# A change to a kernel

A Trainium2 kernel in raw Bass. Each change is traced through the code before it is run; then its result is given, and at the end why.

## The inputs

From the reference program:

~~~python
D_MODEL = 1024
BATCH = 1
SEQ = 256
DEPTH = 2
MIX_WIDTH = D_MODEL
GDN_HEADS = 4
GDN_HEAD_DIM = 128
GDN_WIDTH = GDN_HEADS * GDN_HEAD_DIM
GDN_CONV = 4
GDN_CHUNK = 64
NSA_HEADS = 8
NSA_KV_HEADS = 2
NSA_HEAD_DIM = 64
NSA_WIDTH = NSA_HEADS * NSA_HEAD_DIM
NSA_KV_WIDTH = NSA_KV_HEADS * NSA_HEAD_DIM
CMP_LEN = 32
CMP_STRIDE = 16
CMP_HIDDEN = 2 * NSA_HEAD_DIM
SEL_BLOCK = 64
N_SELECT = 16
WINDOW = 512
Q_BLOCK = 128
ROPE_THETA = 500000.0
ROT_DIM = NSA_HEAD_DIM // 4
D_FF = 2816
N_ADA = 9
NORM_EPS = 1e-6
IN_SIZES = (3 * GDN_WIDTH, GDN_WIDTH, GDN_HEADS, GDN_HEADS,
            NSA_WIDTH, NSA_KV_WIDTH, NSA_KV_WIDTH, NSA_KV_WIDTH,
            NSA_KV_WIDTH, NSA_KV_WIDTH, NSA_KV_WIDTH, 3 * NSA_HEADS)
IN_WIDTH = sum(IN_SIZES)
DEPTH_2 = 1
MLA_HEADS = 8
QK_NOPE = 64
QK_ROPE = 32
V_DIM = 64
Q_LORA = 384
KV_LORA = 256
ROPE_BASE = 10000.0
MLA_OUT = MLA_HEADS * V_DIM
RWKV_HEADS = 8
RWKV_HEAD = 64
RWKV_DIM = RWKV_HEADS * RWKV_HEAD
DECAY_LORA = 64
N_DIR = 2
def setup_inputs(seed=0):
    out = dict(first_inputs(seed))
    for name, value in second_inputs(seed + 1).items():
        if name != "x":
            out[name + "_2"] = value
    return out
def setup_inputs(seed=0):
    import zlib
    import numpy as np
    out = dict(_drawn_inputs(seed))
    spreads = {}
    factors = {'gdn_norm_g': 4.202,
     'cmp_pe_k': 4.237,
     'nsa_norm_g': 3.153,
     'norm_mix_g_2': 3.089,
     'q_norm_g_2': 8.0,
     'kv_norm_g_2': 4.82,
     'k_k_2': 25.93,
     'k_a_2': 2.877,
     'lnx_g_2': 43.56,
     'lnx_b_2': 58.6,
     'gate_b_2': 24.249,
     'router_expert_b_2': 51.6,
     'norm_final_g_2': 7.913,
     'norm_ffn_g_2': 8.0,
     'router_group_b_2': 8.0}
    for name, (base, spread) in spreads.items():
        noise = np.random.default_rng([zlib.crc32(name.encode()), seed]).standard_normal(out[name].shape)
        drawn = base * np.exp(spread * noise) if base else spread * noise
        out[name] = __import__('jax').numpy.asarray(drawn.astype(out[name].dtype))
    for name, factor in factors.items():
        out[name] = (out[name] * factor).astype(out[name].dtype)
    return out
~~~

## The kernel

This version passes the check below. Parts that the changes do not touch are left out, as marked.

~~~python
from contextlib import ExitStack
import numpy as np
import concourse.bass as bass
from concourse import mybir
F32 = mybir.dt.float32
I32 = mybir.dt.int32
ALU = mybir.AluOpType
ACT = mybir.ActivationFunctionType
AX_X = mybir.AxisListType.X
P = 128
D = 1024
KT = D // P
T = 256
TT = T // P
DEPTH = 2
D_FF = 2816
FT = D_FF // P
GDN_H = 4
NSA_R = 4
# ... lines 20 to 26 stand in the diff
BIG = 1e30
RING = 12
CHUNK = 1024
ADA = 72
ADA_FRONT = 2 * KT
FFN = 3 * FT
MIX = 27
INV_LEVELS = 7
GATES_EARLY = 7
STREAM = {}
_at = 0
STREAM["ada"] = _at
_at += ADA_FRONT
for _l in range(DEPTH):
    for _name, _n in (("ffn0", FFN), ("mix", MIX), ("cmp", 8), ("mixout", 8), ("ffn1", FFN)):
# ... lines 42 to 51 stand in the diff
def pairs_before(call):
    return sum(n for _, _, n in ADA_CALLS[1:call]) // 2
def pairs_in_slot(call, s):
    return sum(len(range(s, n // 2, ADA_SLOTS)) for _, _, n in ADA_CALLS[1:call])
BY_DVE = (0, 4)
NORMS_SHIFTED = (0, 1, 2, 3, 4, 5)
NORMS_TO_H = (0, 1, 2, 3, 4, 5, 7, 8)
def h_tile_of(n, k):
    by_act = [t for t in range(KT) if t not in BY_DVE]
    earlier = [m for m in NORMS_TO_H if m < n]
    if n in NORMS_SHIFTED and k in by_act:
        return "h_tile_act", len(by_act) * len(earlier) + by_act.index(k) + 1
    before = sum(len(BY_DVE) if m in NORMS_SHIFTED else KT for m in earlier)
    return "h_tile_dve", before + (BY_DVE.index(k) if n in NORMS_SHIFTED else k) + 1
PARAMS = {}
# ... lines 67 to 77 left out
N_PARAMS = _at
CONSTS = {}
_at = 0
# ... lines 81 to 94 stand in the diff
    t = {}
    t["ident"] = (i == j)
    t["ones"] = np.ones((P, P))
# ... lines 98 to 106 left out
    for name, block in (("perm_nsa", 64), ("perm_mla", 32)):
        half = 8 if block == 64 else 16
# ... lines 109 to 119 left out
    t["half_pi"] = np.full((P, 1), np.pi / 2)
    t["one"] = np.ones((P, 1))
    q = np.arange(T).reshape(TT, P).T[:, :, None]
# ... lines 123 to 129 stand in the diff
            b = 1 << level
            m = (i // (2 * b) == j // (2 * b)) & (i // b % 2 == 0) & (j // b % 2 == 1)
            masks.append(m if direction == 0 else m.T)
# ... lines 133 to 138 left out
def pack(x):
    f = np.float32
    def col_tiles(w):
        k, n = w.shape
        return w.reshape(k // P, P, n // P, P).transpose(2, 1, 0, 3).reshape(n // P, P, k)
    stream = np.zeros((N_CHUNKS + DEPTH * ADA - ADA_FRONT, P, CHUNK), f)
    def put(at, chunks):
        stream[at:at + len(chunks)] = chunks
    def swiglu(at, gate, up, down):
        n = len(gate)
        g = np.array([0] + [2 + 3 * i for i in range(n - 1)])
        o = np.array([4 + 3 * i for i in range(n - 1)] + [3 * n - 1])
        stream[at + g], stream[at + g + 1], stream[at + o] = gate, up, down
# ... lines 152 to 155 left out
    for l in range(DEPTH):
# ... lines 157 to 162 left out
        cols = [w[:, 0:2048], w[:, 2056:2568][:, nsa_q]]
# ... lines 164 to 182 left out
    wa = np.concatenate([x["w_up_2"][0].reshape(P, 512), x["a_up_2"][0].reshape(P, 512)], 1)
    gu = np.concatenate([x["g_up_2"][0], np.zeros((P, 512), f)], 1)
    put(STREAM["up"], np.stack([wa, gu]))
# ... lines 186 to 193 stand in the diff
        return np.broadcast_to(np.ascontiguousarray(v).reshape(1, -1), (P, v.size))
    two = lambda v: np.concatenate([v, v], -1)
# ... lines 196 to 212 left out
    }
    params = np.concatenate([np.asarray(p[n], f).reshape(P, -1) for n in PARAMS], 1)
# ... lines 215 to 223 stand in the diff
        if name not in sems:
            sems[name] = ctx.enter_context(nc.semaphore(name))
        return sems[name]
    def sb(name, shape, dt=F32):
        return ctx.enter_context(nc.sbuf_tensor(name, shape, dt))
    ring = sb("ring", [P, RING, 8, P])
    par = sb("par", [P, N_PARAMS])
    cst = sb("cst", [P, N_CONSTS])
    xt = sb("xt", [P, KT, T])
    h = sb("h", [P, KT, T])
    sq = sb("sq", [P, KT, T])
# ... lines 235 to 239 left out
    cond = sb("cond", [P, KT])
    cos_t = sb("cos_t", [P, T])
    sin_t = sb("sin_t", [P, T])
# ... lines 243 to 249 stand in the diff
    mod_rows = arena[:, 20000:20512]
    cond_chunk = cond[:, :].unsqueeze(1).unsqueeze(3).broadcast_to((P, 2, KT, P))
    ps = ctx.enter_context(nc.psum_tensor("ps", [P, 8, 512], F32))
    def bank(b, *dims):
        v = ps[:, b, :]
        if len(dims) == 2:
            return v[:, 0:dims[0] * dims[1]].rearrange("p (a b) -> p a b", b=dims[1])
        if len(dims) == 3:
            return v[:, 0:dims[0] * dims[1] * dims[2]].rearrange("p (a b c) -> p a b c", b=dims[1], c=dims[2])
        return v[:, 0:dims[0]] if dims else v
    def const(name, *dims):
        at, n = CONSTS[name]
        v = cst[:, at:at + n]
        if len(dims) == 2:
            return v.rearrange("p (a b) -> p a b", b=dims[1])
        return v
    def param(name, at=0, n=None):
        first, width = PARAMS[name]
        return par[:, first + at:first + at + (width if n is None else n)]
    ident, ones, block_ones = const("ident"), const("ones"), const("block_ones")
    eps_c = const("eps")
# ... lines 271 to 276 stand in the diff
        def __init__(self, eng, name):
            self.eng, self.sem, self.n = eng, S(name), 0
        def __call__(self, ins):
            self.n += 1
            ins.then_inc(self.sem, 1)
            self.eng.wait_ge(self.sem, self.n)
    steps = {}
    def own(eng, name):
        if name not in steps:
            steps[name] = Steps(eng, name)
        return steps[name]
    def bc(v, n, axis=1):
        shape = list(v.shape)
        shape.insert(axis, n)
        return v.unsqueeze(axis).broadcast_to(tuple(shape))
    def setup_act(act):
        act.dma_start(par[:, :], params).then_inc(S("tables_loaded"), 16)
        act.dma_start(cst[:, 0:N_EARLY], consts[:, 0:N_EARLY]).then_inc(S("tables_loaded"), 16)
        act.dma_start(xt[:, :, :], x_t).then_inc(S("x_loaded"), 16)
# ... lines 296 to 305 left out
        own_dve = own(dve, "dve_step")
# ... lines 307 to 332 left out
    def stream_sp(sp):
        for s in range(RING):
            sp.dma_start(ring[:, s], weights[s].rearrange("p (k n) -> p k n", n=P)).then_inc(landed[s], 16)
        turns = N_CHUNKS // RING
        with sp.Fori(1, turns) as turn:
            for s in range(RING):
                sp.wait_ge(S("chunk_used"), RING * turn + (s + 1 - RING))
                sp.dma_start(ring[:, s], weights[bass.ds(RING * turn + s, 1)].rearrange("a p (k n) -> p (a k) n", n=P))\
                  .then_inc(landed[s], 16)
# ... lines 342 to 347 stand in the diff
            for g in range(4):
                i = STREAM["ada"] + 2 * k + g // 2
                if g % 2 == 0:
                    wait_chunk(pe, i)
                cols = chunk(i).rearrange("p a n -> p (a n)")[:, (g % 2) * 512:(g % 2 + 1) * 512]
                mm = pe.matmul(ps[32 * g:32 * g + 32, 7, :], cond[:, k:k + 1].broadcast_to((P, 32)), cols,
                               start=(k == 0), stop=(k == KT - 1))
                if g % 2 == 1:
                    mm.then_inc(S("chunk_used"), 1)
# ... lines 357 to 368 left out
        first = N_CHUNKS + 2 * pairs_before(call)
# ... lines 370 to 391 left out
    def ada_pair_dve(dve, call, q, turn=None):
        before = pairs_before(call)
        at = 0 if turn is None else turn
# ... lines 395 to 400 left out
        into = ada_acc[:, 2 * q:2 * q + 2] if turn is None else ada_acc[:, bass.ds(turn * (2 * ADA_SLOTS) + 2 * q, 2)]
        dve.tensor_reduce(into, ada_scaled.rearrange("p a k n -> p a n k"), AX_X, ALU.add).then_inc(S("ada_reduced"), 1)
    def mod_dve(dve, call):
        own_dve = own(dve, "dve_step")
        l, at, width = ADA_CALLS[call]
# ... lines 406 to 452 left out
        own_dve = own(dve, "dve_step")
# ... lines 454 to 469 left out
    def wait_h(eng, n, k=None):
# ... lines 471 to 476 left out
    def ffn_pe(pe, n, first, base, norm, ada_call=None):
        per = RING // 3
        def up(f, turn=0):
            gate, value, _ = ffN_CHUNKS(first, f, n)
            for half, i in enumerate((gate, value)):
                wait_chunk(pe, i, turn)
                for k in range(KT):
                    if f == 0 and half == 0:
                        wait_h(pe, norm, k)
                    mm = pe.matmul(bank(4 + f % 2, 2, T)[:, half], chunk(i)[:, k], h[:, k],
                                   start=(k == 0), stop=(k == KT - 1))
                mm.then_inc(S("chunk_used"), 1)
        def down(f, turn=0):
            i = ffN_CHUNKS(first, f, n)[2]
            wait_chunk(pe, i, turn)
            for k in range(KT):
                mm = pe.matmul(bank(k // 2, 2, T)[:, k % 2], chunk(i)[:, k], hidden[:, f % 2],
                               start=(f == 0 and k % 2 == 0), stop=(f == n - 1), skip_group_check=True)
                if f == n - 1 and k in (1, 3, 5):
                    mm.then_inc(S("down_bank"), 1)
            mm.then_inc(S("chunk_used"), 1)
        up(0)
        up(1)
        pe.wait_ge(S("hidden_ready"), base + 1)
        down(0)
        turns = (n - 2) // per
        with pe.Fori(0, turns) as turn:
            for s in range(1, per + 1):
                up(s + 1, turn)
                pe.wait_ge(S("hidden_ready"), turn * per + (base + s + 1))
                down(s, turn)
        for s in range(turns * per + 1, n - 1):
            up(s + 1)
            pe.wait_ge(S("hidden_ready"), base + s + 1)
            down(s)
        if ada_call is not None:
            ada_sums_pe(pe, ada_call)
        pe.wait_ge(S("hidden_ready"), base + n)
        down(n - 1)
    def ffn_act(act, n, first, base):
        def gate(f, turn=None):
            at = 0 if turn is None else turn
            act.wait_ge(S("chunk_used"), 6 * at + ffN_CHUNKS(first, f, n)[1] + 1)
            if f >= 2:
                act.wait_ge(S("hidden_ready"), 2 * at + (base + f - 1))
            act.activation(silu_gate[:, f % 2], bank(4 + f % 2, 2, T)[:, 0], ACT.Silu).then_inc(S("silu_ready"), 1)
        gate(0)
        gate(1)
# ... lines 525 to 546 stand in the diff
            product(f)
            for _ in range(front[f]):
                ada_pair_dve(dve, ada_call, q)
# ... lines 550 to 562 left out
        for b in range(4):
            if b < 3:
                dve.wait_ge(S("down_bank"), 3 * ffn_call + b + 1)
            else:
# ... lines 567 to 576 stand in the diff
        v = arena[:, at:at + n]
        names = "abcd"[:len(dims)]
        if len(dims) == 1:
            return v
        return v.rearrange(f"p ({' '.join(names)}) -> p {' '.join(names)}", **dict(zip(names[1:], dims[1:])))
# ... lines 582 to 584 left out
    def inv_pool(pool, call, direction, lt_ready):
        base = 2 * INV_LEVELS * call
        pool.wait_ge(S("consts_loaded"), 16)
        for level in range(INV_LEVELS):
            for b in range(2):
                if level == 0:
                    pool.wait_ge(S("lt_ready"), lt_ready - 1 + b)
                elif level == 1:
                    pool.wait_ge(S("x_updated"), base + b + 1)
# ... lines 594 to 597 left out
    def inv_pe(pe, call):
        base = 2 * INV_LEVELS * call
# ... lines 600 to 620 left out
    def inv_act(act, call):
        base = 2 * INV_LEVELS * call
# ... lines 623 to 627 left out
    def inv_dve(dve, call):
        base = 2 * INV_LEVELS * call
# ... lines 630 to 665 left out
        first = STREAM["mix", l]
# ... lines 667 to 694 left out
    def compress_pe(pe, l):
        first = STREAM["cmp", l]
        for n, win in enumerate((win_v, win_k)):
            pe.wait_ge(S("windows_ready"), 2 * l + n + 1)
            for c in range(4):
                wait_chunk(pe, first + 4 * n + c)
                for g in range(2):
                    half = slice(64 * g, 64 * g + 64)
# ... lines 703 to 716 left out
    def mix_act(act, l):
        first = STREAM["mix", l]
# ... lines 719 to 755 left out
        for g in range(2):
            half = slice(64 * g, 64 * g + 64)
# ... lines 758 to 760 left out
        own_dve = own(dve, "dve_step")
# ... lines 762 to 885 left out
        own_dve = own(dve, "dve_step")
# ... lines 887 to 898 left out
            own_dve(dve.tensor_tensor(beta_mask[:, c], bank(beta_b, 4, P), bc(const("strict"), 4), ALU.mult))
# ... lines 900 to 928 left out
        base = 16 * l
# ... lines 930 to 978 left out
        base = 16 * l
# ... lines 980 to 1013 left out
        own_dve = own(dve, "dve_step")
        base = 16 * l
# ... lines 1016 to 1033 left out
        causal = const("causal", TT, T)
# ... lines 1035 to 1069 left out
    def back_dve(dve, first, call, gate_col=None):
# ... lines 1071 to 1086 left out
        first = STREAM["mla"]
# ... lines 1088 to 1096 left out
        for n, (mean, tiles) in enumerate((("mean_q", range(0, 3)), ("mean_kv", range(3, 5)))):
            for k in tiles:
                mm = pe.matmul(bank(n, T), const(mean), sq[:, k], start=(k == tiles[0]), stop=(k == tiles[-1]))
        mm = pe.matmul(bank(3, T), const("perm_mla"), lat[:, 5], start=True, stop=True)
# ... lines 1101 to 1103 left out
        for name, at, parts, evac in (("uq", 0, 3, 6), ("ukv", 3, 2, 14)):
# ... lines 1105 to 1167 left out
        first = STREAM["mla"]
# ... lines 1169 to 1205 left out
        own_dve = own(dve, "dve_step")
# ... lines 1207 to 1270 left out
    def rwkv_pe(pe):
        first = STREAM["rwkv"]
# ... lines 1273 to 1291 left out
        up = STREAM["up"]
        wait_chunk(pe, up)
        for d in range(2):
# ... lines 1295 to 1315 left out
            for s in range(2):
# ... lines 1317 to 1349 left out
                for hd in range(8):
                    ct = hd // 2
                    cols = slice(ct * P, (ct + 1) * P)
# ... lines 1353 to 1374 left out
        first = STREAM["rwkv"]
# ... lines 1376 to 1427 left out
    def rwkv_dve(dve):
        own_dve = own(dve, "dve_step")
# ... lines 1430 to 1458 left out
        for d in range(2):
# ... lines 1460 to 1474 left out
            into = bonus if d == 0 else b_hat
# ... lines 1476 to 1530 left out
    def merge_pe(pe):
        first = STREAM["gate_late"]
        pe.wait_ge(S("head_std"), 3 * DEPTH + 3)
        for j in range(16 - GATES_EARLY):
# ... lines 1535 to 1538 left out
            mm.then_inc(S("chunk_used"), 1)
        pe.wait_ge(S("rwkv_out"), 1)
        for n, (name, src) in enumerate((("br_mla", o_mla), ("br_rwkv", yw))):
            for j in range(KT):
                i = STREAM[name] + j // 2
                pe.wait_ge(S("branch_evac"), max(KT * n + j - 3, 0))
# ... lines 1545 to 1548 left out
                mm.then_inc(S("branch_tile" if j % 2 == 0 else "chunk_used"), 1)
        pe.wait_ge(S("branch_evac"), 2 * KT)
        back_pe(pe, STREAM["out"], DEPTH, sq)
    def merge_act(act):
        for j in range(16 - GATES_EARLY):
            act.wait_ge(S("chunk_used"), STREAM["gate_late"] + j + 1)
            act.activation(gate_tile(GATES_EARLY + j), bank(j % 4, T), ACT.Sigmoid, bias=param("gate_b", GATES_EARLY + j, 1))\
               .then_inc(S("gate_evac"), 1)
    def merge_dve(dve):
        own_dve = own(dve, "dve_step")
        dve.wait_ge(S("gate_evac"), 16 - GATES_EARLY)
        for n, name in enumerate(("br_mla", "br_rwkv")):
            for j in range(KT):
                if j % 2 == 0:
                    dve.wait_ge(S("branch_tile"), 4 * n + j // 2 + 1)
                else:
                    dve.wait_ge(S("chunk_used"), STREAM[name] + j // 2 + 1)
                if n == 0:
                    dve.tensor_tensor(sq[:, j], bank(4 + j % 4, T), gate_tile(j), ALU.mult).then_inc(S("branch_evac"), 1)
                else:
# ... lines 1569 to 1615 stand in the diff
        def first_largest(values, n, top, eq, at, idx, hot):
            own_dve(dve.tensor_reduce(top, values, AX_X, ALU.max))
            own_dve(dve.tensor_tensor(eq, values, bc(top, n, axis=2), ALU.is_equal))
# ... lines 1619 to 1649 stand in the diff
            stream_sp(sp)
            for b in range(4):
                sp.wait_ge(S("x_ready"), 4 * (3 * DEPTH + 3) + b + 1)
                sp.dma_start(out[:, 2 * b:2 * b + 2], xt[:, 2 * b:2 * b + 2, :]).then_inc(S("out_stored"), 16)
            sp.wait_ge(S("out_stored"), 64)
        @block.tensor
        def _(pe):
# ... lines 1657 to 1673 left out
            mla_pe(pe)
            rwkv_pe(pe)
# ... lines 1676 to 1682 stand in the diff
            setup_act(act)
            for l in range(DEPTH):
# ... lines 1685 to 1696 left out
            mla_act(act)
            rwkv_act(act)
# ... lines 1699 to 1705 stand in the diff
            for l in range(DEPTH):
                ada_pool(pool, 2 * l + 1)
                inv_pool(pool, l, 0, gdn_lt(l) + 2)
                if l + 1 < DEPTH:
                    ada_pool(pool, 2 * l + 2)
# ... lines 1711 to 1716 stand in the diff
            for l in range(DEPTH):
                norm_dve(dve, 3 * l, mod_a[:, 0], mod[:, 0:KT], ada_call=0 if l == 0 else None)
                ffn_dve(dve, FT, STREAM["ffn0", l], 2 * l * FT, mod_g[:, 0], 2 * l, ada_call=2 * l + 1)
# ... lines 1720 to 1728 left out
            mla_dve(dve)
            rwkv_dve(dve)
# ... lines 1731 to 1744 stand in the diff
    build(nc, *args)
    r = run_bass_kernel_spmd(nc, [{f"in_{n}": packed[n] for n in names}], core_ids=[0])
    return np.ascontiguousarray(r.results[0]["out_t"].transpose(2, 1, 0)).reshape(1, T, D)
~~~

## The check

Each version is built for the chip and then run in the instruction-level simulator with its race detector on. The run must end, and the outputs must be finite and agree with the reference within bounds. A version can fail by a data race, a semaphore race, a deadlock, NaN or inf, wrong values, a read of memory that it has not written, or a refusal by the build. The simulator fills memory that was never written with NaN and refuses most reads of bytes that still belong to an earlier tile.

## Change 1, to the kernel above

~~~diff
--- before.py
+++ after.py
@@ -20,7 +20,9 @@
 CMP_LEN, CMP_STRIDE = 32, 16
 N_CMP = (T - CMP_LEN) // CMP_STRIDE + 1
 N_EXP, N_GRP, D_EXP = 32, 4, 256
-ET = N_EXP * D_EXP // P
+QUAD, SLOTS = 4, 32
+QUADS, OVER = N_EXP // QUAD, 4
+PIECES = 6
 EPS = 1e-6
 LNX_EPS = 64e-5
 KAPPA = float(np.exp(np.float32(-0.5)))
@@ -42,10 +44,13 @@
         STREAM[_name, _l] = _at
         _at += _n
 for _name, _n in (("mla", 6), ("uq", 3), ("ukv", 3), ("rwkv", 15), ("gate", GATES_EARLY), ("up", 2), ("gate_late", 16 - GATES_EARLY),
-                  ("br_mla", 4), ("br_rwkv", 4), ("out", 8), ("moe", 3 * ET)):
+                  ("br_mla", 4), ("br_rwkv", 4), ("out", 8)):
     STREAM[_name] = _at
     _at += _n
 N_CHUNKS = _at
+N_MOE = (QUADS - 1) * QUAD * PIECES
+MOE_ORDER = (("expert", 0), ("expert", 1), ("expert", 2), ("over", 0), ("expert", 3), ("expert", 4), ("over", 1),
+             ("expert", 5), ("over", 2), ("expert", 6), ("over", 3), ("expert", 7))
 ADA_CALLS = ((0, 0, ADA_FRONT), (0, ADA_FRONT, ADA - ADA_FRONT), (1, 0, ADA // 3), (1, ADA // 3, ADA - ADA // 3))
 ADA_PLANS = {1: ((2, 2), 8), 2: ((2, 1), 3), 3: ((2, 1), 7)}
 ADA_SLOTS = 3
@@ -81,14 +86,16 @@
 for _name, _n in (
     ("ident", P), ("ones", P), ("mean_d", P), ("inv_freq", 1), ("eps", 1), ("lnx_eps", 1), ("half_pi", 1), ("one", 1),
     ("mean_gdn", P), ("block_ones", P), ("block_mean", P),
-    ("mean_q", P), ("mean_kv", P), ("triu", P), ("cum_mask", P), ("strict", P), ("perm_nsa", P), ("perm_mla", P),
-    ("causal", TT * T), ("cmp_mask", TT * 16), ("iota", 36),
+    ("mean_q", P), ("mean_kv", P), ("triu", P), ("cum_mask", P), ("perm_nsa", P), ("perm_mla", P),
+    ("causal", TT * T), ("cmp_mask", TT * 16),
     ("inv_masks", 2 * INV_LEVELS * P), ("cos_mla", T), ("sin_mla", T), ("wkv_masks", 2 * 3 * P),
+    ("strict", P), ("iota", P), ("iota_p", 1), ("thresholds", T // SLOTS - 1),
 ):
     CONSTS[_name] = (_at, _n)
     _at += _n
 N_CONSTS = _at
 N_EARLY = CONSTS["mean_gdn"][0]
+N_TEMPS = CONSTS["strict"][0] - N_EARLY
 def constants():
     f = np.float32
     i, j = np.arange(P)[:, None], np.arange(P)[None, :]
@@ -123,7 +130,9 @@
     t["causal"] = np.where(np.arange(T)[None, None, :] <= q, 0.0, -BIG)
     end = np.arange(16) * CMP_STRIDE + CMP_LEN - 1
     t["cmp_mask"] = np.where((end <= q) & (np.arange(16) < N_CMP), 0.0, -BIG)
-    t["iota"] = np.broadcast_to(np.arange(36), (P, 36))
+    t["iota"] = np.broadcast_to(np.arange(P), (P, P))
+    t["iota_p"] = np.arange(P)[:, None]
+    t["thresholds"] = np.broadcast_to(SLOTS * np.arange(1, T // SLOTS), (P, T // SLOTS - 1))
     masks = []
     for direction in range(2):
         for level in range(INV_LEVELS):
@@ -186,8 +195,9 @@
     for name, w in (("br_mla", x["w_br_mla_2"][0]), ("br_rwkv", x["w_br_rwkv_2"][0])):
         put(STREAM[name], w.reshape(4, P, 4, 2, P).transpose(2, 1, 3, 0, 4).reshape(4, P, CHUNK))
     put(STREAM["out"], col_tiles(x["w_out_2"][0]))
-    experts = [np.concatenate([col_tiles(x[n][0, e]) for e in range(N_EXP)]) for n in ("w1_2", "w3_2")]
-    swiglu(STREAM["moe"], experts[0], experts[1], x["w2_2"][0].reshape(ET, P, D))
+    up = np.concatenate([x["w1_2"][0], x["w3_2"][0]], 2).reshape(N_EXP, KT, P, 2 * D_EXP).transpose(0, 2, 1, 3)
+    down = x["w2_2"][0].reshape(N_EXP, D_EXP // P, P, D).transpose(0, 2, 1, 3)
+    experts = np.concatenate([up.reshape(N_EXP * P, KT * 2 * D_EXP), down.reshape(N_EXP * P, -1)], 1).astype(f)
     def feat(v):
         return np.ascontiguousarray(v).reshape(-1, P).T
     def rows(v):
@@ -215,9 +225,9 @@
     assert params.shape == (P, N_PARAMS)
     x_t = x["x"].reshape(T, KT, P).transpose(2, 1, 0)
     pos = np.broadcast_to(x["positions"].reshape(1, T).astype(np.int32), (P, T))
-    return {"weights": stream, "params": params, "consts": constants(),
+    return {"weights": stream, "experts": np.ascontiguousarray(experts), "params": params, "consts": constants(),
             "x_t": np.ascontiguousarray(x_t), "pos": np.ascontiguousarray(pos)}
-def build(nc, weights, params, consts, x_t, pos, out):
+def build(nc, weights, experts, params, consts, x_t, pos, out):
     ctx = ExitStack()
     sems = {}
     def S(name):
@@ -243,7 +253,7 @@
     silu_gate = sb("silu_gate", [P, 2, T])
     hidden = sb("hidden", [P, 2, T])
     hid_raw = sb("hid_raw", [P, 2, T])
-    arena = sb("arena", [P, 23700])
+    arena = sb("arena", [P, QUAD * PIECES * CHUNK])
     ada_pair = arena[:, 0:6 * CHUNK].rearrange("p (s a k n) -> p s a k n", s=ADA_SLOTS, a=2, n=P)
     ada_scaled = arena[:, 6 * CHUNK:8 * CHUNK].rearrange("p (a k n) -> p a k n", a=2, n=P)
     ada_acc = arena[:, 8 * CHUNK:8 * CHUNK + (ADA - ADA_FRONT) * P].rearrange("p (j n) -> p j n", n=P)
@@ -271,6 +281,8 @@
     landed = [S(f"chunk_landed{i}") for i in range(RING)]
     def chunk(i):
         return ring[:, i % RING]
+    def flat_chunk(i):
+        return chunk(i).rearrange("p a n -> p (a n)")
     def wait_chunk(eng, i, turn=0):
         eng.wait_ge(landed[i % RING], 16 * (i // RING + 1) + 16 * turn)
     class Steps:
@@ -342,6 +354,13 @@
         for i in range(turns * RING, N_CHUNKS):
             sp.wait_ge(S("chunk_used"), i + 1 - RING)
             sp.dma_start(chunk(i), weights[i].rearrange("p (k n) -> p k n", n=P)).then_inc(landed[i % RING], 16)
+        with sp.Fori(0, QUADS - 1) as quad:
+            for i in range(QUAD * PIECES):
+                piece, e = i // QUAD, i % QUAD
+                sp.wait_ge(S("chunk_used"), quad * (QUAD * PIECES) + (N_CHUNKS + i + 1 - RING))
+                sp.dma_start(flat_chunk(N_CHUNKS + i),
+                             experts[bass.ds(quad * (QUAD * P) + (QUAD + e) * P, P), piece * CHUNK:(piece + 1) * CHUNK])\
+                  .then_inc(landed[(N_CHUNKS + i) % RING], 16)
     def ada_front_pe(pe):
         pe.wait_ge(S("cond_ready"), 1)
         for k in range(KT):
@@ -525,22 +544,14 @@
         with act.Fori(0, (n - 2) // 2) as turn:
             gate(2, turn)
             gate(3, turn)
-    def ffn_dve(dve, n, first, base, gate_col, ffn_call, weight=None, ada_call=None):
+    def ffn_dve(dve, n, first, base, gate_col, ffn_call, ada_call=None):
         def product(f, turn=None):
             at = 0 if turn is None else turn
             dve.wait_ge(S("silu_ready"), 2 * at + (base + f + 1))
             if f >= 2:
                 dve.wait_ge(S("chunk_used"), 6 * at + ffN_CHUNKS(first, f - 2, n)[2] + 1)
             up = bank(4 + f % 2, 2, T)[:, 1]
-            if weight is None:
-                dve.tensor_tensor(hidden[:, f % 2], silu_gate[:, f % 2], up, ALU.mult).then_inc(S("hidden_ready"), 1)
-                return
-            dve.tensor_tensor(hid_raw[:, f % 2], silu_gate[:, f % 2], up, ALU.mult).then_inc(S("hid_raw"), 1)
-            dve.wait_ge(S("hid_raw"), 2 * at + (f + 1))
-            w = weight[:, f // 2, :] if turn is None else weight[:, bass.ds(turn + f // 2, 1), :].rearrange("p a t -> p (a t)")
-            dve.tensor_tensor(hidden[:, f % 2], hid_raw[:, f % 2], w, ALU.mult).then_inc(S("hidden_ready"), 1)
-        if weight is not None:
-            dve.wait_ge(S("weight_rows"), N_EXP // 2)
+            dve.tensor_tensor(hidden[:, f % 2], silu_gate[:, f % 2], up, ALU.mult).then_inc(S("hidden_ready"), 1)
         front, turns = ((0, 0), 0) if ada_call is None else ADA_PLANS[ada_call]
         q = 0
         for f in range(2):
@@ -567,10 +578,7 @@
                 dve.wait_ge(S("chunk_used"), first + 3 * n)
             for k in (2 * b, 2 * b + 1):
                 into = bank(b, 2, T)[:, k % 2]
-                if gate_col is None:
-                    last = dve.tensor_tensor(xt[:, k], into, xt[:, k], ALU.add)
-                else:
-                    last = dve.scalar_tensor_tensor(xt[:, k], into, gate_col[:, k:k + 1], xt[:, k], ALU.mult, ALU.add)
+                last = dve.scalar_tensor_tensor(xt[:, k], into, gate_col[:, k:k + 1], xt[:, k], ALU.mult, ALU.add)
             last.then_inc(S("x_ready"), 1)
     def place(at, *dims):
         n = int(np.prod(dims))
@@ -1569,47 +1577,64 @@
                     own_dve(dve.tensor_tensor(mixed_part[:, j % 2], bank(4 + j % 4, T), gate_tile(KT + j), ALU.mult))
                     dve.tensor_tensor(sq[:, j], sq[:, j], mixed_part[:, j % 2], ALU.add).then_inc(S("branch_evac"), 1)
         back_dve(dve, STREAM["out"], DEPTH)
-    weight_rows = place(0, N_EXP, T)
-    logit_t = place(8192, T)
-    logits, shown = place(8448, TT, 36), place(8520, TT, 4)
-    g_eq, g_at, g_hot, g_pen = (place(8528 + 8 * n, TT, 4) for n in range(4))
-    e_masked, e_eq, e_at, e_hot1, e_hot2, e_weight = (place(8560 + 64 * n, TT, 32) for n in range(6))
-    g_max, g_idx, g_sum, m1, m2, e_idx, e_gap, e_exp, e_w1, e_w2 = (place(8944 + 2 * n, TT) for n in range(10))
-    weight_t = place(9000, T)
+    region = arena[:, :].rearrange("p (e n) -> p e n", e=QUAD)
+    REGION_FIRST = (16, 16, 32, 32)
+    def region_sem(piece):
+        return piece if piece < 2 else piece // 2 + 1
+    def late(at, *dims):
+        n = int(np.prod(dims))
+        assert at + n <= N_TEMPS
+        v = cst[:, N_EARLY + at:N_EARLY + at + n]
+        names = "abcd"[:len(dims)]
+        if len(dims) == 1:
+            return v
+        return v.rearrange(f"p ({' '.join(names)}) -> p {' '.join(names)}", **dict(zip(names[1:], dims[1:])))
+    logits, shown = late(0, TT, 36), late(72, TT, 4)
+    g_eq, g_at, g_hot, g_pen = (late(80 + 8 * n, TT, 4) for n in range(4))
+    e_masked, e_eq, e_at, hot, e_pos, e_pos_v, e_weight = (late(112 + 64 * n, TT, 32) for n in range(7))
+    e_hot, e_part = late(560, 2, TT, 32), late(688, 2, TT, 32)
+    g_max, g_idx, g_sum, m1, m2, e_idx, e_gap, e_exp, e_w1 = (late(816 + 2 * n, TT) for n in range(9))
+    e_w = late(836, 2, TT)
+    spare, spare_sum, spare_end = late(840, N_EXP, T // SLOTS - 1), late(1064, N_EXP), late(1096, N_EXP)
+    before, after = late(1128, QUAD * OVER, N_EXP), late(1640, QUAD * OVER)
+    row_f, row = late(1656, QUAD * OVER), late(1672, QUAD * OVER).bitcast(I32)
+    over_at, over_at_quad = late(1688, 2, TT), late(1692, OVER, 2, TT)
+    slot_hot, slot_w = late(1708, 2, TT, P), late(2220, 2, TT, P)
+    slot_part = late(2732, TT, P)
+    to_tok = late(2988, 2, T)
+    h_tok = sq[:, :, :].rearrange("p a t -> p (a t)").rearrange("p (t d) -> p t d", t=TT)
+    x_slot = h[:, 0:4, :].rearrange("p a (b s) -> p (a b) s", s=P)
+    y_slot = h[:, 4:8, :].rearrange("p a t -> p (a t)")
+    hid_slot, hid_feat = hidden[:, 0], hid_raw[:, 0].rearrange("p (a s) -> p a s", s=P)
+    LOGITS_DONE, H_TURNED, POS_DONE = 1, 1, 6
+    GROUP_ARG, HOT_READY, GAP_READY, ROWS_READY = 1, 2, 3, 4
+    H_TOK, GROUP_EXP, GAP_EXP = 4, 5, 6
     def route_pe(pe):
         for k in range(KT):
             wait_h(pe, 8, k)
-            mm = pe.matmul(ps[0:36, 0, 0:T], param("router_w", 36 * k, 36), h[:, k], start=(k == 0), stop=(k == KT - 1))
-        mm.then_inc(S("logits_done"), 1)
-        pe.wait_ge(S("logits_t"), 1)
+            for t in range(TT):
+                mm = pe.matmul(ps[:, t, 0:36], h[:, k, t * P:(t + 1) * P], param("router_w", 36 * k, 36), start=(k == 0), stop=(k == KT - 1))
+        mm.then_inc(S("route_by_pe"), 1)
         for t in range(TT):
-            mm = pe.transpose(bank(1, TT, 36)[:, t], logit_t[0:36, t * P:(t + 1) * P], ident[0:36, 0:36])
-        mm.then_inc(S("logits_turned"), 1)
-        pe.wait_ge(S("weights_ready"), 1)
+            for b in range(2):
+                for k in range(4):
+                    mm = pe.transpose(bank(4 + 2 * t + b, 4, P)[:, k], h[:, 4 * b + k, t * P:(t + 1) * P], ident)
+                mm.then_inc(S("route_by_pe"), 1)
+        pe.wait_ge(S("route_by_dve"), HOT_READY)
+        pe.matmul(ps[:, 2, 0:32], const("strict"), hot[:, 0], start=True, stop=True)
+        pe.matmul(ps[:, 2, 32:64], const("strict"), hot[:, 1], start=True, stop=False)
+        pe.matmul(ps[:, 2, 32:64], ones, hot[:, 0], start=False, stop=True)
         for t in range(TT):
-            mm = pe.transpose(ps[0:N_EXP, 2, t * P:(t + 1) * P], e_weight[:, t, :], ident)
-        mm.then_inc(S("weights_turned"), 1)
-        pe.wait_ge(S("weights_t"), 1)
-        for n in range(N_EXP // 2):
-            if n >= 4:
-                pe.wait_ge(S("weight_rows"), n - 3)
-            for e in range(2):
-                one_hot = ident[0:N_EXP, 2 * n + e:2 * n + e + 1].broadcast_to((N_EXP, P))
-                mm = pe.matmul(bank(4 + n % 4, 2, T)[:, e], one_hot, weight_t[0:N_EXP, :], start=True, stop=True)
-            mm.then_inc(S("weight_rows_done"), 1)
-        pe.wait_ge(S("weight_rows"), N_EXP // 2)
+            mm = pe.matmul(ps[:, 3, 0:32], ones, hot[:, t], start=(t == 0), stop=(t == TT - 1))
+        mm.then_inc(S("route_by_pe"), 1)
     def route_act(act):
-        act.wait_ge(S("logits_done"), 1)
-        act.activation(logit_t[0:36, :], ps[0:36, 0, 0:T], ACT.Copy).then_inc(S("logits_t"), 1)
-        act.wait_ge(S("group_arg"), 1)
-        act.activation(shown[:, :, :], shown[:, :, :], ACT.Exp).then_inc(S("group_exp"), 1)
-        act.wait_ge(S("gap_ready"), 1)
-        act.activation(e_exp, e_gap, ACT.Exp).then_inc(S("gap_exp"), 1)
-        act.wait_ge(S("weights_turned"), 1)
-        act.activation(weight_t[0:N_EXP, :], ps[0:N_EXP, 2, 0:T], ACT.Copy).then_inc(S("weights_t"), 1)
-        for n in range(N_EXP // 2):
-            act.wait_ge(S("weight_rows_done"), n + 1)
-            act.activation(weight_rows[:, 2 * n:2 * n + 2, :], bank(4 + n % 4, 2, T), ACT.Copy).then_inc(S("weight_rows"), 1)
+        for b in range(4):
+            act.wait_ge(S("route_by_pe"), H_TURNED + b + 1)
+            act.activation(h_tok[:, b // 2, (b % 2) * 512:(b % 2 + 1) * 512], bank(4 + b), ACT.Copy).then_inc(S("route_by_act"), 1)
+        act.wait_ge(S("route_by_dve"), GROUP_ARG)
+        act.activation(shown[:, :, :], shown[:, :, :], ACT.Exp).then_inc(S("route_by_act"), 1)
+        act.wait_ge(S("route_by_dve"), GAP_READY)
+        act.activation(e_exp, e_gap, ACT.Exp).then_inc(S("route_by_act"), 1)
     def route_dve(dve):
         own_dve = own(dve, "dve_step")
         iota = const("iota")
@@ -1619,31 +1644,227 @@
             own_dve(dve.scalar_tensor_tensor(at, eq, -1000.0, bc(iota[:, 0:n], TT), ALU.mult, ALU.add))
             own_dve(dve.tensor_reduce(idx, at, AX_X, ALU.min))
             own_dve(dve.tensor_tensor(hot, at, bc(idx, n, axis=2), ALU.is_equal))
-        dve.wait_ge(S("logits_turned"), 1)
-        own_dve(dve.tensor_tensor(logits[:, :, :], bank(1, TT, 36), bc(param("router_b"), TT), ALU.add))
-        groups, experts = logits[:, :, 0:N_GRP], logits[:, :, N_GRP:36]
+        dve.wait_ge(S("route_by_pe"), LOGITS_DONE)
+        own_dve(dve.tensor_tensor(logits[:, :, :], ps[:, 0:2, 0:36], bc(param("router_b"), TT), ALU.add))
+        groups, by_expert = logits[:, :, 0:N_GRP], logits[:, :, N_GRP:36]
         first_largest(groups, N_GRP, g_max, g_eq[:, :, :], g_at[:, :, :], g_idx, g_hot[:, :, :])
-        dve.tensor_tensor(shown[:, :, :], groups, bc(g_max, N_GRP, axis=2), ALU.subtract).then_inc(S("group_arg"), 1)
+        dve.tensor_tensor(shown[:, :, :], groups, bc(g_max, N_GRP, axis=2), ALU.subtract).then_inc(S("route_by_dve"), 1)
         own_dve(dve.tensor_scalar(g_pen[:, :, :], g_hot[:, :, :], 1.0, BIG, ALU.subtract, ALU.mult))
         per = N_EXP // N_GRP
         for t in range(TT):
-            last = dve.tensor_tensor(e_masked[:, t].rearrange("p (g e) -> p g e", e=per), experts[:, t].rearrange("p (g e) -> p g e", e=per),
+            last = dve.tensor_tensor(e_masked[:, t].rearrange("p (g e) -> p g e", e=per), by_expert[:, t].rearrange("p (g e) -> p g e", e=per),
                                      bc(g_pen[:, t], per, axis=2), ALU.add)
         own_dve(last)
-        first_largest(e_masked[:, :, :], N_EXP, m1, e_eq[:, :, :], e_at[:, :, :], e_idx, e_hot1[:, :, :])
-        own_dve(dve.scalar_tensor_tensor(e_masked[:, :, :], e_hot1[:, :, :], -BIG, e_masked[:, :, :], ALU.mult, ALU.add))
-        first_largest(e_masked[:, :, :], N_EXP, m2, e_eq[:, :, :], e_at[:, :, :], e_idx, e_hot2[:, :, :])
-        dve.tensor_tensor(e_gap, m2, m1, ALU.subtract).then_inc(S("gap_ready"), 1)
-        dve.wait_ge(S("group_exp"), 1)
+        first_largest(e_masked[:, :, :], N_EXP, m1, e_eq[:, :, :], e_at[:, :, :], e_idx, e_hot[:, 0])
+        own_dve(dve.scalar_tensor_tensor(e_masked[:, :, :], e_hot[:, 0], -BIG, e_masked[:, :, :], ALU.mult, ALU.add))
+        first_largest(e_masked[:, :, :], N_EXP, m2, e_eq[:, :, :], e_at[:, :, :], e_idx, e_hot[:, 1])
+        dve.tensor_tensor(hot[:, :, :], e_hot[:, 0], e_hot[:, 1], ALU.add).then_inc(S("route_by_dve"), 1)
+        dve.tensor_tensor(e_gap, m2, m1, ALU.subtract).then_inc(S("route_by_dve"), 1)
+        dve.wait_ge(S("route_by_dve"), HOT_READY)
+        dve.wait_ge(S("route_by_act"), GROUP_EXP)
         own_dve(dve.tensor_reduce(g_sum, shown[:, :, :], AX_X, ALU.add))
-        dve.wait_ge(S("gap_exp"), 1)
+        dve.wait_ge(S("route_by_act"), GAP_EXP)
         own_dve(dve.tensor_scalar(e_w1, e_exp, 1.0, None, ALU.add))
         own_dve(dve.tensor_tensor(e_w1, e_w1, g_sum, ALU.mult))
-        own_dve(dve.reciprocal(e_w1, e_w1))
-        own_dve(dve.tensor_tensor(e_w2, e_w1, e_exp, ALU.mult))
-        dve.tensor_tensor(e_hot1[:, :, :], e_hot1[:, :, :], bc(e_w1, N_EXP, axis=2), ALU.mult)
-        own_dve(dve.tensor_tensor(e_hot2[:, :, :], e_hot2[:, :, :], bc(e_w2, N_EXP, axis=2), ALU.mult))
-        dve.tensor_tensor(e_weight[:, :, :], e_hot1[:, :, :], e_hot2[:, :, :], ALU.add).then_inc(S("weights_ready"), 1)
+        own_dve(dve.reciprocal(e_w[:, 0], e_w1))
+        own_dve(dve.tensor_tensor(e_w[:, 1], e_w[:, 0], e_exp, ALU.mult))
+        own_dve(dve.tensor_tensor(e_part[:, :, :, :], e_hot[:, :, :, :], bc(e_w[:, :, :], N_EXP, axis=3), ALU.mult))
+        dve.tensor_tensor(e_weight[:, :, :], e_part[:, 0], e_part[:, 1], ALU.add)
+        dve.wait_ge(S("route_by_pe"), POS_DONE)
+        own_dve(dve.scalar_tensor_tensor(e_pos[:, :, :], bank(2, TT, N_EXP), 1.0, hot[:, :, :], ALU.add, ALU.mult))
+        slots_dve(dve, 0)
+        slots_dve(dve, 1)
+        own_dve(dve.tensor_tensor(spare[:, :, :], bc(ps[:, 3, 0:N_EXP], T // SLOTS - 1, axis=2), bc(const("thresholds"), N_EXP), ALU.is_gt))
+        own_dve(dve.tensor_reduce(spare_sum, spare[:, :, :], AX_X, ALU.add))
+        own_dve(dve.tensor_tensor_scan(spare_end, ones[:, 0:N_EXP], spare_sum, 0.0, ALU.mult, ALU.add))
+        own_dve(dve.tensor_tensor(before[:, :, :], bc(spare_end, QUAD * OVER), bc(iota[:, 0:QUAD * OVER], N_EXP, axis=2), ALU.is_le))
+        own_dve(dve.tensor_reduce(after, before[:, :, :], AX_X, ALU.add))
+        own_dve(dve.tensor_scalar(row_f, after, float(P), const("iota_p"), ALU.mult, ALU.add))
+        dve.tensor_copy(row, row_f).then_inc(S("route_by_dve"), 1)
+        own_dve(dve.tensor_tensor(spare_end, spare_end, spare_sum, ALU.subtract))
+        own_dve(dve.tensor_scalar(spare_end, spare_end, float(SLOTS), float(-SLOTS - 1), ALU.mult, ALU.add))
+        dve.tensor_tensor(e_pos_v[:, :, :], e_pos[:, :, :], bc(spare_end, TT), ALU.add)
+        own_dve(dve.tensor_scalar(e_eq[:, :, :], e_pos[:, :, :], SLOTS + 0.5, -1e6, ALU.is_lt, ALU.mult))
+        own_dve(dve.tensor_tensor(e_pos_v[:, :, :], e_pos_v[:, :, :], e_eq[:, :, :], ALU.add))
+        own_dve(dve.tensor_tensor(e_part[:, :, :, :], e_hot[:, :, :, :], bc(e_pos_v[:, :, :], 2), ALU.mult))
+        own_dve(dve.tensor_reduce(over_at[:, :, :], e_part[:, :, :, :], AX_X, ALU.add))
+        for j in range(OVER):
+            last = dve.tensor_scalar(over_at_quad[:, j], over_at[:, :, :], float(-P * j), None, ALU.add)
+        own_dve(last)
+    def slots_dve(dve, n):
+        own_dve = own(dve, "dve_step")
+        iota = const("iota")
+        kind, q = MOE_ORDER[n]
+        hot_n, w_n = slot_hot[:, n % 2], slot_w[:, n % 2]
+        if kind == "expert":
+            by_slot = lambda v: v.rearrange("p t (e s) -> p t e s", s=SLOTS)
+            mine = slice(QUAD * q, QUAD * (q + 1))
+            places = iota[:, 1:SLOTS + 1].unsqueeze(1).unsqueeze(1).broadcast_to((P, TT, QUAD, SLOTS))
+            own_dve(dve.tensor_tensor(by_slot(hot_n), bc(e_pos[:, :, mine], SLOTS, axis=3), places, ALU.is_equal))
+            dve.tensor_tensor(by_slot(w_n), by_slot(hot_n), bc(e_weight[:, :, mine], SLOTS, axis=3), ALU.mult).then_inc(S("slots_ready"), 1)
+            return
+        for t in range(TT):
+            first, second = over_at_quad[:, q, 0, t:t + 1], over_at_quad[:, q, 1, t:t + 1]
+            dve.tensor_scalar(hot_n[:, t], iota, first, None, ALU.is_equal)
+            dve.tensor_scalar(w_n[:, t], iota, first, e_w[:, 0, t:t + 1], ALU.is_equal, ALU.mult)
+            last = dve.tensor_scalar(slot_part[:, t], iota, second, e_w[:, 1, t:t + 1], ALU.is_equal, ALU.mult)
+        own_dve(last)
+        for t in range(TT):
+            dve.scalar_tensor_tensor(hot_n[:, t], iota, over_at_quad[:, q, 1, t:t + 1], hot_n[:, t], ALU.is_equal, ALU.add)
+        dve.tensor_tensor(w_n, w_n, slot_part[:, :, :], ALU.add).then_inc(S("slots_ready"), 1)
+    def in_region(n):
+        return MOE_ORDER[n][0] == "over" or MOE_ORDER[n][1] == 0
+    def expert_piece(n, piece, e):
+        kind, q = MOE_ORDER[n]
+        if in_region(n):
+            return region[:, e, piece * CHUNK:(piece + 1) * CHUNK]
+        return flat_chunk(N_CHUNKS + (q - 1) * QUAD * PIECES + piece * QUAD + e)
+    def wait_piece(pe, n, piece, e):
+        kind, q = MOE_ORDER[n]
+        if kind == "over":
+            pe.wait_ge(S(f"region_landed{e}"), REGION_FIRST[e] + 16 * (q + 1))
+        elif q == 0:
+            pe.wait_ge(S(f"region_landed{region_sem(piece)}"), REGION_FIRST[region_sem(piece)])
+        else:
+            wait_chunk(pe, N_CHUNKS + (q - 1) * QUAD * PIECES + piece * QUAD + e)
+    def region_count(n):
+        return sum(in_region(m) for m in range(n + 1))
+    def wait_up(eng, n):
+        if in_region(n):
+            eng.wait_ge(S("region_up"), region_count(n))
+        else:
+            eng.wait_ge(S("chunk_used"), N_CHUNKS + (MOE_ORDER[n][1] - 1) * QUAD * PIECES + 4 * QUAD)
+    def wait_down(eng, n):
+        if in_region(n):
+            eng.wait_ge(S("region_used"), region_count(n))
+        else:
+            eng.wait_ge(S("chunk_used"), N_CHUNKS + MOE_ORDER[n][1] * QUAD * PIECES)
+    def over_pool(pool):
+        pool.wait_ge(S("branch_evac"), 2 * KT)
+        for piece in range(PIECES):
+            pool.dma_start(region[:, :, piece * CHUNK:(piece + 1) * CHUNK],
+                           experts[0:QUAD * P, piece * CHUNK:(piece + 1) * CHUNK].rearrange("(e p) n -> p e n", p=P))\
+                .then_inc(S(f"region_landed{region_sem(piece)}"), 16)
+        pool.wait_ge(S("route_by_dve"), ROWS_READY)
+        for j in range(OVER):
+            pool.wait_ge(S("region_used"), j + 1)
+            for e in range(QUAD):
+                pool.indirect_dma_start(region[:, e, :], None, experts[:, :],
+                                        bass.IndirectOffsetOnAxis(ap=row[:, QUAD * j + e:QUAD * j + e + 1], axis=0),
+                                        bounds_check=N_EXP * P - 1, oob_is_err=False).then_inc(S(f"region_landed{e}"), 16)
+    def moe_pe(pe):
+        last = len(MOE_ORDER) - 1
+        def gather(n):
+            pe.wait_ge(S("slots_ready"), n + 1)
+            if n == 0:
+                pe.wait_ge(S("route_by_act"), H_TOK)
+            elif n >= 2:
+                pe.wait_ge(S("y_slot"), 2 * (n - 1))
+            for k in range(KT):
+                for t in range(TT):
+                    mm = pe.matmul(bank(6 + k // 4, 4, P)[:, k % 4], h_tok[:, t, k * P:(k + 1) * P], slot_hot[:, n % 2, t],
+                                   start=(t == 0), stop=(t == TT - 1))
+                if k % 4 == 3:
+                    mm.then_inc(S("gathered"), 1)
+        def up(n):
+            if n >= 1:
+                pe.wait_ge(S("to_tok"), n)
+            pe.wait_ge(S("x_slot"), 2 * (n + 1))
+            for k in range(KT):
+                for e in range(QUAD):
+                    if k % 2 == 0:
+                        wait_piece(pe, n, k // 2, e)
+                    cols = slice((k % 2) * 512, (k % 2 + 1) * 512)
+                    mm = pe.matmul(ps[32 * e:32 * e + 32, 4, :], x_slot[:, k, SLOTS * e:SLOTS * (e + 1)], expert_piece(n, k // 2, e)[:, cols],
+                                   start=(k == 0), stop=(k == KT - 1))
+                    if k % 2 == 1 and not in_region(n):
+                        mm.then_inc(S("chunk_used"), 1)
+            if in_region(n):
+                mm.then_inc(S("region_up"), 1)
+        def turn(n):
+            pe.wait_ge(S("hidden_ready"), 4 * FT + n + 1)
+            if n >= 1:
+                pe.wait_ge(S("hid_feat"), n)
+            for j in range(2):
+                mm = pe.transpose(ps[:, 5, j * P:(j + 1) * P], hid_slot[:, j * P:(j + 1) * P], ident)
+            mm.then_inc(S("hid_turned"), 1)
+            for t in range(TT):
+                mm = pe.transpose(ps[:, 4, t * P:(t + 1) * P], slot_w[:, n % 2, t], ident)
+            mm.then_inc(S("w_turned"), 1)
+        def down(n):
+            pe.wait_ge(S("hid_feat"), n + 1)
+            if n < last:
+                pe.wait_ge(S("x_slot"), 2 * (n + 2))
+            for j in range(2):
+                for half in range(2):
+                    for e in range(QUAD):
+                        if half == 0:
+                            wait_piece(pe, n, 4 + j, e)
+                        mm = pe.matmul(ps[32 * e:32 * e + 32, 6 + half, :], hid_feat[:, j, SLOTS * e:SLOTS * (e + 1)],
+                                       expert_piece(n, 4 + j, e)[:, half * 512:(half + 1) * 512], start=(j == 0), stop=(j == 1))
+                        if half == 1 and not in_region(n):
+                            mm.then_inc(S("chunk_used"), 1)
+                    if j == 1 and half == 0:
+                        mm.then_inc(S("y_half"), 1)
+            if in_region(n):
+                mm.then_inc(S("region_used"), 1)
+        def combine(n):
+            pe.wait_ge(S("to_tok"), n + 1)
+            pe.wait_ge(S("y_slot"), 2 * (n + 1))
+            for k in range(KT):
+                mm = pe.matmul(bank(k // 2, 2, T)[:, k % 2], y_slot[:, k * P:(k + 1) * P], to_tok[:, n % 2],
+                               start=(n == 0 and k % 2 == 0), stop=(n == last), skip_group_check=True)
+                if n == last and k % 2 == 1:
+                    mm.then_inc(S("down_bank"), 1)
+        gather(0)
+        for n in range(last + 1):
+            up(n)
+            if n < last:
+                gather(n + 1)
+            turn(n)
+            if n >= 1:
+                combine(n - 1)
+            down(n)
+        combine(last)
+    def moe_act(act):
+        last = len(MOE_ORDER) - 1
+        def x_evac(n):
+            act.wait_ge(S("gathered"), 2 * n + 1)
+            act.activation(x_slot[:, 0:4], bank(6, 4, P), ACT.Copy).then_inc(S("x_slot"), 1)
+        x_evac(0)
+        for n in range(last + 1):
+            wait_up(act, n)
+            if n >= 1:
+                act.wait_ge(S("hidden_ready"), 4 * FT + n)
+            act.activation(silu_gate[:, 0], ps[:, 4, 0:T], ACT.Silu).then_inc(S("silu_ready"), 1)
+            if n < last:
+                x_evac(n + 1)
+            act.wait_ge(S("hid_turned"), n + 1)
+            act.activation(hid_feat, bank(5, 4, P)[:, 0:2], ACT.Copy).then_inc(S("hid_feat"), 1)
+            act.wait_ge(S("y_half"), n + 1)
+            act.activation(y_slot[:, 0:512], bank(6), ACT.Copy).then_inc(S("y_slot"), 1)
+    def moe_dve(dve):
+        last = len(MOE_ORDER) - 1
+        def x_evac(n):
+            dve.wait_ge(S("gathered"), 2 * n + 2)
+            dve.tensor_copy(x_slot[:, 4:8], bank(7, 4, P)).then_inc(S("x_slot"), 1)
+        x_evac(0)
+        for n in range(last + 1):
+            dve.wait_ge(S("silu_ready"), 4 * FT + n + 1)
+            if n >= 1:
+                dve.wait_ge(S("hid_turned"), n)
+            dve.tensor_tensor(hid_slot, silu_gate[:, 0], ps[:, 4, T:2 * T], ALU.mult).then_inc(S("hidden_ready"), 1)
+            if n < last:
+                x_evac(n + 1)
+            dve.wait_ge(S("w_turned"), n + 1)
+            dve.tensor_copy(to_tok[:, n % 2], ps[:, 4, 0:T]).then_inc(S("to_tok"), 1)
+            if n + 2 <= last:
+                slots_dve(dve, n + 2)
+            wait_down(dve, n)
+            dve.tensor_copy(y_slot[:, 512:1024], bank(7)).then_inc(S("y_slot"), 1)
+        for b in range(4):
+            dve.wait_ge(S("down_bank"), 3 * 4 + b + 1)
+            dve.tensor_tensor(xt[:, 2 * b:2 * b + 2, :], bank(b, 2, T), xt[:, 2 * b:2 * b + 2, :], ALU.add).then_inc(S("x_ready"), 1)
     with nc.Block() as block:
         @block.sync
         def _(sp):
@@ -1676,7 +1897,7 @@
             merge_pe(pe)
             norm_pe(pe, 8)
             route_pe(pe)
-            ffn_pe(pe, ET, STREAM["moe"], 4 * FT, 8)
+            moe_pe(pe)
             norm_pe(pe, 9)
         @block.scalar
         def _(act):
@@ -1699,7 +1920,7 @@
             merge_act(act)
             norm_act(act, 8)
             route_act(act)
-            ffn_act(act, ET, STREAM["moe"], 4 * FT)
+            moe_act(act)
             norm_act(act, 9)
         @block.gpsimd
         def _(pool):
@@ -1711,6 +1932,7 @@
             for d in range(2):
                 for s in range(2):
                     inv_pool(pool, wkv_call(d, s), d, 2 * wkv_call(d, s) + 2)
+            over_pool(pool)
         @block.vector
         def _(dve):
             setup_dve(dve)
@@ -1731,14 +1953,14 @@
             merge_dve(dve)
             norm_dve(dve, 8, param("norm_ffn_g"))
             route_dve(dve)
-            ffn_dve(dve, ET, STREAM["moe"], 4 * FT, None, 4, weight_rows)
+            moe_dve(dve)
             norm_dve(dve, 9, param("norm_final_g"), into=xt)
 def kernel(**inputs):
     import concourse.bacc as bacc
     from concourse.bass_utils import run_bass_kernel_spmd
     packed = pack({k: np.asarray(v) for k, v in inputs.items()})
     nc = bacc.Bacc("TRN2", target_bir_lowering=False, num_devices=1)
-    names = ("weights", "params", "consts", "x_t", "pos")
+    names = ("weights", "experts", "params", "consts", "x_t", "pos")
     args = [nc.dram_tensor(f"in_{n}", packed[n].shape, mybir.dt.from_np(packed[n].dtype), kind="ExternalInput").ap()
             for n in names]
     args.append(nc.dram_tensor("out_t", (P, KT, T), F32, kind="ExternalOutput").ap())
~~~

### Trace

**Step 1. The hunks in order.**
- Constants: `ET` goes. `QUAD, SLOTS = 4, 32`, `QUADS, OVER = 8, 4` and `PIECES = 6` arrive.
- Stream: "moe" leaves it, so `N_CHUNKS` shrinks. `MOE_ORDER` has 12 entries.
- `CONSTS`: "strict" and a wider "iota" move to the end, with `iota_p` and `thresholds` new. `N_TEMPS` is the span from mean_gdn to strict.
- `pack`: a new DRAM input `experts`, 4096 x 6144.
- `arena` grows to 24576 words. `flat_chunk` is new.
- `stream_sp`: a second `Fori` fills the ring from `experts`.
- `ffn_dve`: the `weight` and `gate_col is None` paths go.
- Routing: `late` temporaries lie over used constants, `route_by_*` semaphores, banks 0-7.
- `slots_dve`, `over_pool` and `moe_pe/act/dve`: banks 0-7, `region` = arena, `x_slot`/`y_slot` in `h`, `h_tok` in `sq`.
- Callers and `names` follow.

**Step 2. Space and overlaps.** Do the `late` tiles fit and stay disjoint? The span is 9·128 + 512 + 32 + 1792 + 512 + 768 = 4768 words. The offsets run 0, 72, 80..112, 112+64·7=560, 688, 816, 834 (next 836), 840, 1064, 1096, 1128, 1640, 1656, 1672, 1688, 1692, 1708, 2220, 2732, 2988, 3500. Each starts at or after its predecessor's end. For SBUF, arena grows by 3504 bytes and `cst` by 400. The full total cannot be formed, because `par` and lines 235-239 are left out, so this remains a residual risk.

**Step 3. Overwritten constants.** Does anything still read them? The first late write is `logits`, after `route_by_pe` reaches 1, hence after norm 8. Later code uses `ident`, `ones`, "strict", "iota", `iota_p` and `thresholds`, all outside the span. The norm constants `mean_d` and `eps` come before `N_EARLY`. GDN, MLA and RWKV readers precede the merge, whose results feed norm 8. Closed by the position of "strict" at the end.

**Step 4. The ring.** Slot of `N_CHUNKS + i` over `quad`: each trip adds 24, a multiple of 12, so slots are stable. The wait for i=0, quad=0 is `N_CHUNKS + 1 - 12`, the use of the slot's former chunk. Consumption order: `up` increments at odd k per e, giving piece·4+e for 0..15; `down` increments at half 1 for 16..23. That equals the load order. For expert 7 the last index is N_CHUNKS+167, which is `quad`=6, i=23; its row block is 6·512+(4+3)·128 = 3968, ending at 4096. In bounds. `wait_down` for q=7 needs N_CHUNKS+168, which is exact.

**Step 5. Layout of `experts`.** Piece p<4 holds k=2p and 2p+1, each 512 columns (w1 | w3), as `cols` reads them. Pieces 4 and 5 hold w2 rows j·128+p, matching `hid_feat[:, j]`. Agrees.

**Step 6. Region loads.** Can the load at `branch_evac` 16 overwrite live arena data? The sixteenth increment is on the last DVE op that reads `mixed_part`; the gate tiles are read before it, and `o_mla` and `yw` are read by matmuls whose results DVE has already consumed. `back_pe` reads `sq`. Nothing printed reads arena afterwards. The semaphores get 16, 16, 32, 32 from six pieces, equal to `REGION_FIRST`, so the shared ones are awaited in full.

Indirect loads: j=0 waits `region_used` 1 (end of expert 0's `down`); j=3 waits 4 (over 2). The over q wait is FIRST+16(q+1). No earlier gather remains in flight on that semaphore, since PE awaited it before incrementing `region_used`. The Trainium skill's DMA page says only the full count means all data landed, and these waits are for full counts.

**Step 7. Spare blocks.** `spare_sum` counts thresholds 32..224 below the expert's count. The inclusive scan gives ends; `before` counts ends ≤ v, so `after` is the expert owning block v, or 32 beyond the total. Row 4096+p then fails `bounds_check` and the earlier finite region data stays; those slots have zero inputs and weights. With 512 assignments and at most 256 per expert, the extra blocks number at most 15, so 16 suffice. e_pos=33 maps to start·32+0. Non-overflow gets −1e6 and matches no iota value. "strict"'s definition is left out; either triangle gives distinct positions within a token tile, and tile 1 adds the `ones` count.

**Step 8. Route counters.** PE: logits 1, four transpose groups 2-5, positions 6. ACT waits H_TURNED+b+1 = 2..5, then gives 4 copies, 5 and 6. DVE: shown 1, hot 2, gap 3, row 4. All match the names. Each part of `sq` is overwritten only after its own group of transposes, later on PE than `back_pe`'s reads. Could `dve.tensor_tensor(e_weight...)`, without its own step, be read early? `own_dve` on `e_pos` follows it, and its wait precedes `slots_dve`.

**Step 9. Banks in the first trips.** `gather(0)` writes banks 6 and 7 after H_TOK 4. `up(0)` waits x_slot 2 and writes bank 4. `gather(1)` reuses 6 and 7, already evacuated by that wait. `turn(0)` waits hidden_ready 4·FT+1, so both ACT's gate read and DVE's value read of bank 4 are over before the weight transposes land there. `down(0)` waits x_slot 4, then writes 6 and 7. `y_half` lets ACT read bank 6 while PE is in bank 7. `up(1)` waits to_tok 1.

**Step 10. Middle and last trips.** n=5: `gather(6)` waits y_slot 10, the pair of down(4). `turn(5)` waits hid_feat 5 before bank 5. `combine(4)` precedes `down(5)`, so y_slot's rewrite is behind its reader. to_tok[1] of n=5 was last read by combine(3), before turn(5). `slots_dve(7)` follows w_turned 6, after gather(5) and turn(5) read that half. n=11 skips gather; `combine(11)` waits y_slot 24. `down_bank` goes 13..16, matching 12+b+1.

**Step 11. Accumulation bits.** `up` starts once per quadrant of bank 4 at k=0; the PSUM page makes groups in different quadrants independent. `combine` starts only at n=0, even k; odd k finds cleared bits and overwrites. Banks 0-3 receive no other `start` after routing.

**Step 12. Cycles.** Can engines wait in a circle? `gather(n+1)` needs slots from DVE's trip n−1 and y(n−1). DVE's trip n needs silu(n), then gathered(n+1), then w_turned(n), which is PE's own order. ACT takes silu, x, hid_feat and y in that order too. Pool needs region_used only from earlier downs. No cycle.

**Step 13. Operands.** DVE ops have at most one PSUM input; `by_slot` patterns have three free dimensions; pointer scalars are all fp32; Pool touches no PSUM.

**Step 14. Weighing.** No fault is established. The riskiest new access is the indirect load over `region`, closed by `pool.wait_ge(S("region_used"), j + 1)`. The residual risks are the unseen SBUF total and unseen norm scratch. The forecast is that it passes.

Verdict before the run: it passes the check (chance of passing: 77 in 100).

### Result

The version passed the check. It also gave the right result on a Trainium2 chip.

## Why change 1 passed

A near version failed with a data race:

~~~text
PsumBankConflict: PSUM bank conflict (core 0): Activation READ(ps) and the earlier PE WRITE(ps) both use PSUM bank 5, partitions 0-31, and nothing orders them: the earlier instruction is PE instruction #5561 and engine Activation is only synchronized with PE instructions through #5559.
Prior Instruction I-5567 :  PE Matmult out=[dt.float32@ps_set+2944:[[4096, 128], [1, 128]]] in=[dt.float32@cst_set:[[5421, 128], [1, 128]], dt.float32@cst_set+2737:[[5421, 128], [1, 128]]] start_tensor_calc=True stop_tensor_calc=True is_transpose=True tile_size=(128, 128) tile_position=(0, 0)  update:S[w_turned]++1
[cut]
~~~

From that version to this one (the hunks that bear on the fault; 2 others are left out):

~~~diff
--- before.py
+++ after.py
@@ -1769,5 +1769,5 @@
         def up(n):
             if n >= 1:
-                pe.wait_ge(S("hidden_ready"), 4 * FT + n)
+                pe.wait_ge(S("to_tok"), n)
             pe.wait_ge(S("x_slot"), 2 * (n + 1))
             for k in range(KT):
@@ -1789,8 +1789,6 @@
                 mm = pe.transpose(ps[:, 5, j * P:(j + 1) * P], hid_slot[:, j * P:(j + 1) * P], ident)
             mm.then_inc(S("hid_turned"), 1)
-            if n >= 1:
-                pe.wait_ge(S("to_tok"), n)
             for t in range(TT):
-                mm = pe.transpose(ps[:, 5, T + t * P:T + (t + 1) * P], slot_w[:, n % 2, t], ident)
+                mm = pe.transpose(ps[:, 4, t * P:(t + 1) * P], slot_w[:, n % 2, t], ident)
             mm.then_inc(S("w_turned"), 1)
         def down(n):
@@ -1860,5 +1858,5 @@
                 x_evac(n + 1)
             dve.wait_ge(S("w_turned"), n + 1)
-            dve.tensor_copy(to_tok[:, n % 2], ps[:, 5, T:2 * T]).then_inc(S("to_tok"), 1)
+            dve.tensor_copy(to_tok[:, n % 2], ps[:, 4, 0:T]).then_inc(S("to_tok"), 1)
             if n + 2 <= last:
                 slots_dve(dve, n + 2)
~~~

The deciding rule is from the PSUM page: two engines must not touch one bank and quadrant at once, even at disjoint columns. The message applies the same rule.

The near version put both transposes of `turn` in bank 5. `mm.then_inc(S("hid_turned"), 1)` released ACT's `hid_feat` copy, which reads bank 5, while PE went on to the weight transposes in columns T to 2T; its wait on `to_tok` there covers only the previous trip. Nothing made PE wait for that copy. The printed output offset 2944 is 5·512 + 384, the t = 1 weight transpose. Its input offset 2737 is 389 + 2220 + 128, `slot_w` half 0. ACT was ordered only through #5559, likely the second hidden transpose. The trip n is not printed.

This version writes the weights to `ps[:, 4, t * P:(t + 1) * P]`. `pe.wait_ge(S("hidden_ready"), 4 * FT + n + 1)` puts that write after DVE's product, which itself waited for ACT's Silu, so both earlier readers of bank 4 are done. `pe.wait_ge(S("to_tok"), n)` in `up` keeps the next expert matmuls off bank 4 until DVE has copied the weights. Bank 5 keeps one reader, and the next `turn` waits for it through `hid_feat`.

The trace in hindsight. The forecast was right. Step 9 decided it: `turn(0)` waits for "hidden_ready 4·FT+1", so both reads of bank 4 end before the weight transposes. Step 10 adds the `hid_feat` wait that guards bank 5. 

Steps 3 and 6 rest partly on left-out lines: the other readers of the constants, and the placement of the gate tiles, `o_mla` and `yw`. Step 7 leans on the unseen "strict" matrix and assumes that an out-of-bounds gather leaves the old data. The pass settles the SBUF total and the norm scratch doubts of step 14 for this build. By step 7's own bound of 15 extra blocks, the sixteenth block is always beyond the total, so this run did gather rows out of bounds, and the outputs stayed right.

To carry over. When a change places two PE results in one PSUM bank and quadrant, check that PE waits for the first result's reader before it writes the second, or that this reader is released only after the second write, even at other columns. When a result moves to another bank, check that bank's earlier readers and its next writer.
